# A change to a kernel

A Trainium2 kernel in Tile. Each change is traced through the code before it is run; then its result is given, and at the end why.

## The inputs

From the reference program:

~~~python
D_MODEL = 1024
BATCH = 1
SEQ = 1024
DEPTH = 2
DEC_BATCH = 8
DEC_SEQ = 1
PAST_LEN = 8192
PAGE_SIZE = 128
N_EVEN = (DEPTH + 1) // 2
N_ODD = DEPTH // 2
EPS = 1e-6
A_WIDTH = D_MODEL
A_HEAD_DIM = 64
A_HEADS = A_WIDTH // A_HEAD_DIM
A_GROUPS = 2
A_STATE = 128
A_CONV = 4
A_CONV_DIM = A_WIDTH + 2 * A_GROUPS * A_STATE
SSD_CHUNK = 128
B_WIDTH = D_MODEL
B_CHUNK = 128
B_GROUPS = B_WIDTH // 128
C_WIDTH = D_MODEL
C_CONV = 31
D_WIDTH = D_MODEL
D_HEADS = 16
D_BLOCK = D_WIDTH // D_HEADS
D_CONV = 4
LRU_C = 8.0
EVEN_IN = 2 * A_WIDTH + 2 * A_GROUPS * A_STATE + A_HEADS + 3 * B_WIDTH
EVEN_MIX = A_WIDTH + B_WIDTH
EVEN_SPLITS = [A_WIDTH, A_WIDTH + A_CONV_DIM, A_WIDTH + A_CONV_DIM + A_HEADS,
               A_WIDTH + A_CONV_DIM + A_HEADS + B_WIDTH,
               A_WIDTH + A_CONV_DIM + A_HEADS + 2 * B_WIDTH]
ODD_IN = 3 * C_WIDTH + 2 * D_WIDTH
ODD_MIX = C_WIDTH + D_WIDTH
ODD_SPLITS = [C_WIDTH, 2 * C_WIDTH, 3 * C_WIDTH, 3 * C_WIDTH + D_WIDTH]
~~~

The reference program's inputs, by name, type and shape:

~~~text
x_prompt: float32 [1, 1024, 1024]
x_sample: float32 [8, 1, 1024]
state_ssm: float32 [1, 8, 16, 64, 128]
state_ssd_conv: float32 [1, 8, 3, 1536]
state_ccv: float32 [1, 8, 30, 1024]
state_lru_conv: float32 [1, 8, 3, 1024]
state_lru: float32 [1, 8, 1024]
norm_even: float32 [1, 1024]
w_in_even: float32 [1, 1024, 5648]
ssd_conv_w: float32 [1, 4, 1536]
ssd_conv_b: float32 [1, 1536]
ssd_dt_bias: float32 [1, 16]
ssd_a_log: float32 [1, 16]
ssd_d: float32 [1, 16]
ssd_norm: float32 [1, 1024]
gmlp_ln_g: float32 [1, 1024]
gmlp_ln_b: float32 [1, 1024]
gmlp_w_s: float32 [1, 8, 128, 128]
gmlp_b_s: float32 [1, 8, 128]
w_out_even: float32 [1, 2048, 1024]
norm_odd: float32 [1, 1024]
w_in_odd: float32 [1, 1024, 5120]
ccv_w: float32 [1, 31, 1024]
ccv_b: float32 [1, 1024]
ccv_ln_g: float32 [1, 1024]
ccv_ln_b: float32 [1, 1024]
lru_conv_w: float32 [1, 4, 1024]
lru_conv_b: float32 [1, 1024]
lru_wa: float32 [1, 16, 64, 64]
lru_ba: float32 [1, 1024]
lru_wx: float32 [1, 16, 64, 64]
lru_bx: float32 [1, 1024]
lru_lambda: float32 [1, 1024]
w_out_odd: float32 [1, 2048, 1024]
final_norm: float32 [1024]
~~~

## The kernel

This version passes the check below.

~~~python
from contextlib import ExitStack
import concourse.bass as bass
import concourse.tile as tile
from concourse import mybir
from concourse._compat import with_exitstack
from concourse.masks import make_identity
F32 = mybir.dt.float32
F32R = mybir.dt.float32r
AF = mybir.ActivationFunctionType
OP = mybir.AluOpType
P = 128
L = 1024
NS = 8
NT = L + NS
CH = NT // 3
NB = 8
NC = 8
EPS = 1e-6
WPRI = 700
NTAG = {"xy": 8, "bc": 4, "S": 1, "xx": 2, "ce": 1, "cb": 2, "ld": 2, "ws": 2, "mt": 4}
RELU_ACT = 4
TPRI = 60
CPRI = 4000
LPRI = 200
PROW = {}
_r = 0
for _n, _k in (("ssd_norm", 1), ("gmlp_ln_g", 1), ("gmlp_ln_b", 1), ("norm_odd", 1), ("ccv_w", 31), ("ccv_b", 1),
               ("ccv_ln_g", 1), ("ccv_ln_b", 1), ("lru_conv_w", 4), ("lru_conv_b", 1), ("lru_ba", 1), ("lru_bx", 1),
               ("lru_lambda", 1), ("ssd_d", 1), ("ssd_a_log", 1), ("ssd_conv_w", 4), ("ssd_conv_b", 1)):
    PROW[_n] = _r
    _r += _k
PR_ALL = _r
PROW["bc_w"] = _r
PROW["bc_b"] = _r + 4
PR_BC = _r + 5
S_SSD, S_LRUC, S_LRU, S_BC = 0, 24, 48, 56
SR_ALL, SR_BC = 56, 80
@with_exitstack
def tile_trunk(ctx, tc, a, o):
    nc = tc.nc
    V, S, T, G, SY = nc.vector, nc.scalar, nc.tensor, nc.gpsimd, nc.sync
    cp = ctx.enter_context(tc.tile_pool(name="cp", bufs=1))
    wp = ctx.enter_context(tc.tile_pool(name="wp", bufs=2))
    hp = ctx.enter_context(tc.tile_pool(name="hp", bufs=1))
    sp = ctx.enter_context(tc.tile_pool(name="sp", bufs=2))
    pp = ctx.enter_context(tc.tile_pool(name="pp", bufs=1, space=bass.MemoryType.PSUM))
    dp = ctx.enter_context(tc.tile_pool(name="dp", bufs=1, space=bass.MemoryType.DRAM))
    def blk(tag, name, shape=None, dt=F32):
        return hp.tile(shape or [P, NT], dt, name=name, tag=tag, bufs=NTAG[tag])
    def bank(tag, name):
        return pp.tile([P, 512], F32, name=name, tag=tag, bufs=4 if tag == "mm" else 2)
    def dram(name, shape):
        return dp.tile(shape, F32, name=name, tag=name, bufs=1)
    def rowt(name):
        return sp.tile([38, P], F32, name=name, tag="rows", bufs=2)
    def rowb(src, off, n, parts=P):
        return bass.AP(tensor=src.tensor, offset=src.offset + off, ap=[[0, parts], [1, n]])
    def tok(c):
        return (P, c * P) if c < 8 else (NS, L)
    ident = cp.tile([P, P], F32, name="ident")
    make_identity(nc, ident)
    tri = cp.tile([P, P], F32, name="tri")
    one1 = cp.tile([P, 1], F32, name="one1")
    V.memset(one1, 1.0)
    ones = one1.to_broadcast([P, P])
    one1r = cp.tile([P, 1], F32R, name="one1r")
    V.tensor_copy(one1r, one1)
    onesr = one1r.to_broadcast([P, P])
    V.memset(tri, 1.0)
    G.affine_select(out=tri, in_=tri, pattern=[[1, P]], compare_op=OP.is_ge, fill=0.0, base=0, channel_multiplier=-1)
    epsc = cp.tile([P, 1], F32, name="epsc")
    V.memset(epsc, EPS)
    S.activation(sp.tile([P, 1], F32, name="pre", tag="xst"), epsc, AF.Sqrt)
    hnh = cp.tile([P, NB, NT], F32R, name="hnh")
    hnl = cp.tile([P, NB, NT], F32R, name="hnl")
    hn = [(hnh[:, k, :], hnl[:, k, :]) for k in range(NB)]
    def load_w(src, name, tags=None, pri=WPRI):
        with tc.high_priority(pri):
            raw = wp.tile([P, NB, P], F32, name="wr_" + name, tag="wr")
            SY.dma_start(raw, src.rearrange("(k p) c -> p k c", p=P))
            if tags is None:
                wh = wp.tile([P, NB, P], F32R, name="wh_" + name, tag="wh")
                wl = wp.tile([P, NB, P], F32R, name="wl_" + name, tag="wl")
            else:
                wh = blk(tags[0], "wh_" + name, [P, NB, P], F32R)
                wl = blk(tags[1], "wl_" + name, [P, NB, P], F32R)
            S.copy(wh, raw)
            V.tensor_sub(wl, raw, wh.bitcast(F32))
        return wh, wl
    def chunk(w, xs, c, name, evac, k0=0):
        wh, wl = w
        ps = bank("mm", f"mm_{name}_{c if isinstance(c, int) else c[0]}")
        cs = slice(c * CH, (c + 1) * CH) if isinstance(c, int) else slice(*c)
        out = ps[:, :cs.stop - cs.start]
        for i in range(NB):
            k = (i + k0) % NB
            xh, xl = xs[k]
            T.matmul(out, wh[:, k, :], xh[:, cs], start=i == 0, stop=False)
            T.matmul(out, wh[:, k, :], xl[:, cs], start=False, stop=False)
            T.matmul(out, wl[:, k, :], xh[:, cs], start=False, stop=i == NB - 1)
        evac(out, cs)
    def unit(src, xs, name, evac, k0=0):
        w = load_w(src, name)
        for c in range(3):
            chunk(w, xs, c, name, evac, k0)
    def split(src, h, l):
        S.copy(h, src)
        V.tensor_sub(l, src, h.bitcast(F32))
    def act_evac(dst, func, **kw):
        def f(ps, cs):
            S.activation(dst[:, cs], ps, func, **kw)
        return f
    def copy_evac(dst):
        def f(ps, cs):
            S.copy(dst[:, cs], ps)
        return f
    def windows(lo, width):
        out = []
        for w in range(0, width, P):
            m = min(P, width - w)
            out.append((lo + w + m - P, P - m, w))
        return out
    def rstd_bcast(R, s, n, lo, width, name):
        win = windows(lo, width)
        ps = bank("sA", "nst_" + name)
        for i, (w0, _, _) in enumerate(win):
            T.matmul(ps[:, i:i + 1], s[:, w0:w0 + P], one1, start=True, stop=True)
        st = sp.tile([P, 9], F32, name="st_" + name, tag="nst")[:, :len(win)]
        S.activation(st, ps[:, :len(win)], AF.Sqrt, bias=epsc, scale=1.0 / n)
        V.reciprocal(st, st)
        for q in range(0, len(win), 4):
            ps = bank("sA", f"nb_{name}{q}")
            end = 0
            for i in range(q, min(len(win), q + 4)):
                _, i0, w = win[i]
                end = w + P - i0
                T.matmul(ps[:, w - q * P:end - q * P], st[:, i:i + 1].to_broadcast([P, P]), ident[:, i0:], start=True, stop=True)
            S.copy(R[:, lo + q * P:lo + end], ps[:, :end - q * P])
        return R
    def ones_sum(src, width, name, tags):
        h, l = (blk(t, f"s{i}_" + name, [P, width], F32R) for i, t in zip("hl", tags))
        split(src, h, l)
        out = []
        for q in range(0, width, CH):
            ps = bank("sA", f"sum_{name}{q}")[:, :CH]
            T.matmul(ps, onesr, h[:, q:q + CH], start=True, stop=False)
            T.matmul(ps, onesr, l[:, q:q + CH], start=False, stop=True)
            out.append((slice(q, q + CH), ps))
        return out
    def rstd_wide(R, s, n, name, tags):
        for cs, ps in ones_sum(s, NT, name, tags):
            S.activation(R[:, cs], ps, AF.Sqrt, bias=epsc, scale=1.0 / n)
            V.reciprocal(R[:, cs], R[:, cs])
        return R
    x_p, x_s = a["x_prompt"][0], a["x_sample"].rearrange("b t d -> (b t) d")
    w_in_e, w_out_e = a["w_in_even"][0], a["w_out_even"][0]
    w_in_o, w_out_o = a["w_in_odd"][0], a["w_out_odd"][0]
    ZC, XC, DTC, UC, VC, GC = 0, 1024, 2560, 2576, 3600, 4624
    GAC, GBC, GCC, XDC, GDC = 0, 1024, 2048, 3072, 4096
    xts, ws = [], []
    for c in range(9):
        n = P if c < 8 else NS
        xt = blk("xy" if c < 8 else "ws", f"xt{c}", [P, L])
        SY.dma_start(xt[:n], x_p[c * P:(c + 1) * P] if c < 8 else x_s)
        xts.append(xt)
        if c == 0:
            gb = blk("ws", "gb", [P, L])
            SY.dma_start(gb, rowb(a["norm_even"], 0, L))
        if c in (2, 3):
            col = XC + 1024 + (c - 2) * 256
            ws.append(load_w(w_in_e[:, col:col + P], "BC"[c - 2] + "0", None, 0))
    rws = [blk("cb", "rw_B0"), blk("cb", "rw_C0")]
    def bc_chunk(c):
        for i in range(2):
            chunk(ws[i], hn, c, "BC"[i] + "0", copy_evac(rws[i]))
    def x_norm(c):
        n = P if c < 8 else NS
        xt = xts[c]
        xn = blk("mt", f"xn{c}", [P, L])
        st = sp.tile([P, 1], F32, name=f"xst{c}", tag="xst")
        S.activation(xn[:n], xt[:n], AF.Square, accum_out=st[:n])
        S.activation(st[:n], st[:n], AF.Sqrt, bias=epsc[:n], scale=1.0 / L)
        V.reciprocal(st[:n], st[:n])
        V.scalar_tensor_tensor(xn[:n], xt[:n], st[:n], gb[:n], op0=OP.mult, op1=OP.mult)
        for q in range(2):
            ps = bank(("sA", "sB")[q], f"xnT{c}{q}")
            for i in range(4):
                j = q * 4 + i
                T.transpose(ps[:, i * P:i * P + n], xn[:n, j * P:(j + 1) * P], ident[:n, :n])
            src = ps.rearrange("p (i t) -> p i t", i=4)[:, :, :n]
            dh = hnh[:, q * 4:q * 4 + 4, c * P:c * P + n]
            S.copy(dh, src)
            V.tensor_sub(hnl[:, q * 4:q * 4 + 4, c * P:c * P + n], src, dh.bitcast(F32))
    res0 = dram("res0", [NB, P, NT])
    def keep_x(cs):
        for c in cs:
            n = P if c < 8 else NS
            xo = blk("ld", f"xo{c}", [P, NB, P])
            for q in range(2):
                ps = bank("mm" if c == 0 else "sB", f"xT{c}{q}")
                for i in range(4):
                    j = q * 4 + i
                    T.transpose(ps[:, i * P:i * P + n], xts[c][:n, j * P:(j + 1) * P], ident[:n, :n])
                S.copy(xo[:, q * 4:q * 4 + 4, :n], ps.rearrange("p (i t) -> p i t", i=4)[:, :, :n])
            SY.dma_start(res0[:, :, c * P:c * P + n].rearrange("j p t -> p j t"), xo[:, :, :n])
    for c in range(9):
        x_norm(c)
        if c == 0:
            keep_x((0,))
    pc = cp.tile([P, NB, PR_BC], F32, name="pc")
    sc = cp.tile([P, NB, SR_BC], F32, name="sc")
    def pcol(name, j, k=0):
        return pc[:, j, PROW[name] + k:PROW[name] + k + 1]
    def load_params():
        pr = blk("bc", "pr", [P, L])
        hrow = sp.tile([2, 16], F32, name="hrow", bufs=1)
        SY.dma_start(hrow[0:1], a["ssd_d"])
        SY.dma_start(hrow[1:2], a["ssd_a_log"])
        for name, r in PROW.items():
            if name in ("bc_w", "bc_b", "ssd_d", "ssd_a_log"):
                continue
            src = a[name]
            if name == "ssd_conv_w":
                SY.dma_start(pr[r:r + 4], src[0, :, :L])
                SY.dma_start(pr[PROW["bc_w"]:PROW["bc_w"] + 4, :512], src[0, :, L:])
            elif name == "ssd_conv_b":
                SY.dma_start(pr[r:r + 1], src[:, :L])
                SY.dma_start(pr[PROW["bc_b"]:PROW["bc_b"] + 1, :512], src[:, L:])
            elif len(src.shape) == 3:
                SY.dma_start(pr[r:r + src.shape[1]], src[0])
            else:
                SY.dma_start(pr[r:r + 1], src)
        hexp = blk("bc", "hexp", [2, 16, 64])
        V.tensor_copy(hexp, hrow[:, :, None].to_broadcast([2, 16, 64]))
        SY.dma_start(pr[PROW["ssd_d"]:PROW["ssd_d"] + 2], hexp.rearrange("p h e -> p (h e)"))
        sr = blk("bc", "sr", [P, L])
        ssc = a["state_ssd_conv"][0].rearrange("b k c -> (b k) c")
        SY.dma_start(sr[S_SSD:S_SSD + 24], ssc[:, :L])
        SY.dma_start(sr[S_LRUC:S_LRUC + 24], a["state_lru_conv"][0].rearrange("b k c -> (b k) c"))
        SY.dma_start(sr[S_LRU:S_LRU + 8], a["state_lru"][0])
        SY.dma_start(sr[S_BC:S_BC + 24, :512], ssc[:, L:])
        for t, dst, rb, ra in ((pr, pc, PR_BC, PR_ALL), (sr, sc, SR_BC, SR_ALL)):
            for q in range(2):
                R = rb if q == 0 else ra
                ps = bank("sA", f"pct{rb}{q}")
                for i in range(4):
                    j = q * 4 + i
                    T.transpose(ps[:, i * P:i * P + R], t[:R, j * P:(j + 1) * P], ident[:R, :R])
                V.tensor_copy(dst[:, q * 4:q * 4 + 4, :R], ps.rearrange("p (i t) -> p i t", i=4)[:, :, :R])
    def tail_rows(t, lo, n, name, *outs):
        ps = bank("sA", "tl_" + name)
        T.transpose(ps[:n, :P], t[:, lo:lo + n], ident)
        rows = rowt("rows_" + name)
        S.copy(rows[:n], ps[:n, :P])
        i = 0
        for dst in outs:
            m = dst.shape[0]
            SY.dma_start(dst, rows[i:i + m])
            i += m
    def conv4(rw, dst, w, bcol, srow, j):
        pw, pb = PROW[w], PROW[bcol]
        col = lambda k: pc[:, j, pw + k:pw + k + 1]
        S.activation(dst, rw, AF.Identity, bias=pc[:, j, pb:pb + 1], scale=col(3))
        st = sc[:, j, srow:srow + 24].rearrange("p (b k) -> p k b", k=3)
        for k in range(3):
            V.scalar_tensor_tensor(dst[:, L:], st[:, k, :], col(k), dst[:, L:], op0=OP.mult, op1=OP.add)
        for k in range(3):
            d = 3 - k
            V.scalar_tensor_tensor(dst[:, d:L], rw[:, :L - d], col(k), dst[:, d:L], op0=OP.mult, op1=OP.add)
    def x_post(rw, col, j, bc, dst, name):
        conv4(rw, dst, "bc_w" if bc else "ssd_conv_w", "bc_b" if bc else "ssd_conv_b", S_BC if bc else S_SSD, j)
        S.activation(dst, dst, AF.Silu)
        tail_rows(rw, L - 3, 11, name, o["ssd_conv_prompt"][0, 0, :, col:col + P], o["ssd_conv_sample"][0, :, 2, col:col + P])
    def x_unit(col, j, bc, dst, name):
        rw = blk("mt", f"rw_{name}")
        unit(w_in_e[:, XC + col:XC + col + P], hn, name, copy_evac(rw))
        x_post(rw, col, j, bc, dst, name)
    Bm, Cm, xy = [None, None], [None, None], [None] * 8
    bcs = dram("bcs", [4, NS, P])
    def b_unit(g):
        Bm[g] = blk("bc", f"B{g}")
        x_unit(1024 + g * P, g, True, Bm[g], f"B{g}")
    def c_unit(g):
        Cm[g] = blk("bc", f"C{g}")
        x_unit(1280 + g * P, 2 + g, True, Cm[g], f"C{g}")
    def bc_rows(g):
        ps = bank("sA", f"bcs{g}")
        T.transpose(ps[:NS, :P], Bm[g][:, L:], ident)
        T.transpose(ps[:NS, P:2 * P], Cm[g][:, L:], ident)
        for i in range(2):
            t = rowt(f"bcr{g}{i}")
            S.copy(t[:NS], ps[:NS, i * P:(i + 1) * P])
            SY.dma_start(bcs[2 * g + i], t[:NS])
    def xj(j):
        xy[j] = blk("xy", f"x{j}")
        x_unit(j * P, j, False, xy[j], f"x{j}")
    load_params()
    Bm[0], Cm[0] = blk("bc", "B0"), blk("bc", "C0")
    for c in range(3):
        bc_chunk(c)
    x_post(rws[0], 1024, 0, True, Bm[0], "B0")
    x_post(rws[1], 1280, 2, True, Cm[0], "C0")
    dt = cp.tile([P, 144], F32, name="dt")
    dA = cp.tile([P, 128], F32, name="dA")
    csv = cp.tile([P, 128], F32, name="csv")
    dec = cp.tile([P, 128], F32, name="dec")
    dtot = cp.tile([P, 128], F32, name="dtot")
    sel = cp.tile([32, 16], F32, name="sel")
    dtb = cp.tile([P, 16], F32, name="dtb")
    ea = cp.tile([P, 16], F32, name="ea")
    csd = dram("csd", [8, 16, P])
    def softplus(dst, t, n, name):
        tm = blk("ld", "spt_" + name, [P, 4, n])
        e, s, s2, p = (tm[:, i, :] for i in range(4))
        V.scalar_tensor_tensor(e, t, -1.0, t, op0=OP.mult, op1=OP.max)
        S.activation(e, e, AF.Exp, scale=-1.0)
        V.tensor_scalar(s, e, 2.0, None, op0=OP.add)
        V.reciprocal(s, s)
        V.tensor_mul(s, s, e)
        V.tensor_mul(s2, s, s)
        V.tensor_scalar(p, s2, 1.0 / 15.0, None, op0=OP.mult)
        for q in (13.0, 11.0, 9.0, 7.0, 5.0, 3.0):
            V.scalar_tensor_tensor(p, p, 1.0 / q, s2, op0=OP.add, op1=OP.mult)
        V.scalar_tensor_tensor(p, p, 1.0, s, op0=OP.add, op1=OP.mult)
        V.tensor_scalar(e, t, 0.0, None, op0=OP.max)
        V.scalar_tensor_tensor(dst, p, 2.0, e, op0=OP.mult, op1=OP.add)
    def dt_unit():
        draw = blk("mt", "draw", [32, NT])
        with tc.high_priority(WPRI):
            raw = wp.tile([P, NB, 16], F32, name="wr_dt", tag="wr")
            SY.dma_start(raw, w_in_e[:, DTC:DTC + 16].rearrange("(k p) c -> p k c", p=P))
            whl = wp.tile([P, NB, 32], F32R, name="wh_dt", tag="wh")
            S.copy(whl[:, :, :16], raw)
            V.tensor_sub(whl[:, :, 16:], raw, whl[:, :, :16].bitcast(F32))
        for c in range(3):
            ps = bank("mm", f"mm_dt{c}")
            cs = slice(c * CH, (c + 1) * CH)
            for k, (xh, xl) in enumerate(hn):
                T.matmul(ps[:32, :CH], whl[:, k, :], xh[:, cs], start=k == 0, stop=False)
                T.matmul(ps[:16, :CH], whl[:, k, :16], xl[:, cs], start=False, stop=k == NB - 1)
            S.copy(draw[:, cs], ps[:32, :CH])
        V.tensor_add(sel, ident[:32, :16], ident[:32, 16:32])
        SY.dma_start(dtb, rowb(a["ssd_dt_bias"], 0, 16))
        ear = blk("mt", "ear", [P, 16])
        SY.dma_start(ear, rowb(a["ssd_a_log"], 0, 16))
        S.activation(ea, ear, AF.Exp)
        ps = bank("sA", "dtT")
        T.matmul(ps[:, 128:144], draw[:, :P], sel, start=True, stop=True)
        for c in range(9):
            n, lo = tok(c)
            T.matmul(ps[:n, c * 16:(c + 1) * 16], draw[:, lo:lo + n], sel, start=True, stop=True)
        dtr = blk("ld", "dtr", [P, 144])
        V.tensor_add(dtr.rearrange("p (c h) -> p c h", h=16), ps[:, :144].rearrange("p (c h) -> p c h", h=16),
                     dtb[:, None, :].to_broadcast([P, 9, 16]))
        softplus(dt, dtr, 144, "dt")
        V.scalar_tensor_tensor(dA.rearrange("p (c h) -> p c h", h=16), dt[:, :128].rearrange("p (c h) -> p c h", h=16),
                               -1.0, ea[:, None, :].to_broadcast([P, 8, 16]), op0=OP.mult, op1=OP.mult)
        ps = bank("sA", "cs")
        T.matmul(ps[:, :128], tri, dA, start=True, stop=True)
        T.matmul(ps[:, 128:256], ones, dA, start=True, stop=True)
        V.tensor_copy(csv, ps[:, :128])
        V.tensor_sub(dec, ps[:, 128:256], csv)
        S.activation(dec, dec, AF.Exp)
        S.activation(dtot, ps[:, 128:256], AF.Exp)
        csT = blk("ld", "csT", [16, 8, P])
        for q in range(2):
            ps = bank("sA", f"csT{q}")
            for i in range(4):
                c = q * 4 + i
                T.matmul(ps[:16, i * P:(i + 1) * P], dA[:, c * 16:(c + 1) * 16], tri, start=True, stop=True)
            S.copy(csT[:, q * 4:q * 4 + 4, :], ps[:16].rearrange("p (i t) -> p i t", i=4))
        SY.dma_start(csd.rearrange("c h l -> h c l"), csT)
    st2 = blk("S", "st2", [P, 2, 512])
    def ssd_group(g):
        h0 = g * 8
        st = st2[:, g, :]
        for c in range(NC):
            cs = slice(c * P, (c + 1) * P)
            tg = f"{g}_{c}"
            hs = c * 16 + h0
            cb_b = blk("cb", "csb" + tg, [P, 8, P])
            SY.dma_start(cb_b, rowb(csd, (c * 16 + h0) * P, 8 * P).rearrange("p (h l) -> p h l", h=8))
            px = bank("sB", "px" + tg)
            for i in range(4):
                T.transpose(px[:, i * P:(i + 1) * P], xy[g * 4 + i][:, cs], ident)
            x0 = sp.tile([P, 8, 64], F32, name="x0" + tg, tag="x0", bufs=1)
            V.tensor_mul(x0, px.rearrange("p (h e) -> p h e", h=8), dt[:, hs:hs + 8, None].to_broadcast([P, 8, 64]))
            x1 = blk("xx", "x1" + tg, [P, 2, 8, 64], F32R)
            pd = bank("sB", "pd" + tg)
            V.tensor_mul(pd.rearrange("p (h e) -> p h e", h=8), x0, dec[:, hs:hs + 8, None].to_broadcast([P, 8, 64]))
            xh, xl = (x1[:, i].rearrange("p h e -> p (h e)") for i in range(2))
            split(pd, xh, xl)
            pb = bank("sB", "pb" + tg)
            T.transpose(pb[:, :P], Bm[g][:, cs], ident)
            T.matmul(pb[:, P:2 * P], Bm[g][:, cs], Cm[g][:, cs], start=True, stop=True)
            bth, btl = (sp.tile([P, P], F32R, name=f"bt{i}" + tg, tag="bt" + i, bufs=1) for i in "hl")
            split(pb[:, :P], bth, btl)
            cbm = sp.tile([P, P], F32, name="cbm" + tg, tag="cbm", bufs=1)
            V.tensor_mul(cbm, pb[:, P:2 * P], tri)
            if c:
                ce = blk("ce", "ce" + tg, [P, 8, P])
                S.activation(ce, cb_b, AF.Exp)
                V.tensor_mul(ce, ce, Cm[g][:, None, cs].to_broadcast([P, 8, P]))
            for h in range(8):
                if h < RELU_ACT:
                    S.activation(cb_b[:, h, :], cb_b[:, h, :], AF.Relu, bias=csv[:, hs + h:hs + h + 1], scale=-1.0)
                else:
                    V.tensor_scalar(cb_b[:, h, :], cb_b[:, h, :], csv[:, hs + h:hs + h + 1], 0.0, op0=OP.subtract, op1=OP.min)
            if RELU_ACT:
                S.activation(cb_b[:, :RELU_ACT], cb_b[:, :RELU_ACT], AF.Exp, scale=-1.0)
            if RELU_ACT < 8:
                S.activation(cb_b[:, RELU_ACT:], cb_b[:, RELU_ACT:], AF.Exp)
            V.tensor_mul(cb_b, cb_b, cbm[:, None, :].to_broadcast([P, 8, P]))
            py = bank("sB", "py" + tg)
            for h in range(8):
                r0 = (h % 2) * 64
                dst = py[r0:r0 + 64, (h // 2) * P:(h // 2 + 1) * P]
                T.matmul(dst, x0[:, h, :], cb_b[:, h, :], start=True, stop=c == 0)
                if c:
                    T.matmul(dst, st[:, h * 64:(h + 1) * 64], ce[:, h, :], start=False, stop=True)
            for i in range(4):
                j = g * 4 + i
                V.scalar_tensor_tensor(xy[j][:, cs], xy[j][:, cs], pcol("ssd_d", j), py[:, i * P:(i + 1) * P],
                                       op0=OP.mult, op1=OP.add)
            pn = bank("sB", "pn" + tg)
            T.matmul(pn, bth, xh, start=True, stop=False)
            T.matmul(pn, bth, xl, start=False, stop=False)
            T.matmul(pn, btl, xh, start=False, stop=True)
            if c == 0:
                S.copy(st, pn)
            else:
                s3 = st.rearrange("p (h e) -> p h e", h=8)
                V.tensor_mul(s3, s3, dtot[:, hs:hs + 8, None].to_broadcast([P, 8, 64]))
                V.tensor_add(st, st, pn)
            yield
        pf = bank("sB", f"pf{g}")
        for i in range(4):
            T.transpose(pf[:, i * P:(i + 1) * P], st[:, i * P:(i + 1) * P], ident)
        so = blk("cb", f"so{g}", [P, 4, P])
        S.copy(so, pf.rearrange("p (i n) -> p i n", i=4))
        SY.dma_start(o["ssm_prompt"][0, 0, h0:h0 + 8].rearrange("(i h) p n -> (h p) i n", h=2), so)
    dtc = cp.tile([P, NB, NS], F32, name="dtc")
    dAc = cp.tile([P, NB, NS], F32, name="dAc")
    def sample_dt():
        ps = bank("sA", "dtc")
        dx = blk("ld", "dx", [NS, NS, 16])
        V.tensor_mul(dx, ident[:NS, :NS, None].to_broadcast([NS, NS, 16]), dt[:NS, None, 128:144].to_broadcast([NS, NS, 16]))
        T.matmul(ps[:, :P], ones[:NS], dx.rearrange("p b h -> p (b h)"), start=True, stop=True)
        bc = ps[:, :P].rearrange("p (b j e) -> p e j b", b=NS, e=2)
        for e in range(2):
            V.tensor_copy(dtc[e * 64:(e + 1) * 64], bc[e * 64:(e + 1) * 64, e])
        eac = sp.tile([P, NB], F32, name="eac", bufs=1)
        S.activation(eac, pc[:, :, PROW["ssd_a_log"]], AF.Exp)
        V.scalar_tensor_tensor(dAc, dtc, -1.0, eac[:, :, None].to_broadcast([P, NB, NS]), op0=OP.mult, op1=OP.mult)
        S.activation(dAc, dAc, AF.Exp)
    def ssd_sample(g):
        bb = blk("xx", f"bb{g}", [P, NS, P])
        SY.dma_start(bb, rowb(bcs, 2 * g * NS * P, NS * P).rearrange("p (b n) -> p b n", b=NS))
        cb = blk("xx", f"cbb{g}", [P, NS, P])
        SY.dma_start(cb, rowb(bcs, (2 * g + 1) * NS * P, NS * P).rearrange("p (b n) -> p b n", b=NS))
        for i in range(4):
            j = g * 4 + i
            h = blk("cb", f"h0_{j}", [P, NS, P])
            SY.dma_start(h, a["state_ssm"][0, :, 2 * j:2 * j + 2].rearrange("b h p n -> (h p) b n"))
            xd = sp.tile([P, 2, NS], F32, name=f"xds{j}", tag="xds")
            V.tensor_mul(xd[:, 0], xy[j][:, L:], dtc[:, j, :])
            V.tensor_mul(h, h, dAc[:, j, :, None].to_broadcast([P, NS, P]))
            t = blk("ce", f"hb{j}", [P, NS, P])
            V.tensor_mul(t, bb, xd[:, 0, :, None].to_broadcast([P, NS, P]))
            V.tensor_add(h, h, t)
            SY.dma_start(o["ssm_sample"][0, :, 2 * j:2 * j + 2].rearrange("b h p n -> (h p) b n"), h)
            V.tensor_mul(t, h, cb)
            V.tensor_reduce(xd[:, 1], t, axis=mybir.AxisListType.X, op=OP.add)
            V.scalar_tensor_tensor(xy[j][:, L:], xy[j][:, L:], pcol("ssd_d", j), xd[:, 1], op0=OP.mult, op1=OP.add)
            yield
    vd = dram("vd", [NB, P, NB, P])
    vsd = dram("vsd", [NS, L])
    bst = blk("ws", "bst", [P, NB, NB, 6])
    mv = cp.tile([P, NB, 2], F32, name="mv")
    vsT = cp.tile([P, NB, NS], F32, name="vsT")
    def v_unit(j):
        t = blk("mt", f"vg{j}")
        unit(w_in_e[:, VC + j * P:VC + (j + 1) * P], hn, f"v{j}", copy_evac(t))
        S.activation(t, t, AF.Gelu_apprx_tanh)
        return lambda: v_post(j, t)
    def v_post(j, t):
        stg = blk("mt", f"vstg{j}", [P, NB, P])
        for q in range(2):
            ps = bank("sA", f"vT{j}{q}")
            for i in range(4):
                c = q * 4 + i
                T.transpose(ps[:, i * P:(i + 1) * P], t[:, c * P:(c + 1) * P], ident)
            S.copy(stg[:, q * 4:q * 4 + 4, :], ps.rearrange("p (i t) -> p i t", i=4))
        for c in range(8):
            V.bn_stats(bst[:, c, j, :], stg[:, c, :])
        SY.dma_start(vd[j], stg)
        ps = bank("sA", f"vTs{j}")
        T.transpose(ps[:NS, :P], t[:, L:], ident)
        r = rowt(f"vsr{j}")
        S.copy(r[:NS], ps[:NS, :P])
        SY.dma_start(vsd[:, j * P:(j + 1) * P], r[:NS])
    def v_norm():
        for c in range(8):
            V.bn_aggr(mv[:, c, :], bst[:, c].rearrange("p j s -> p (j s)"))
        S.activation(mv[:, :, 1], mv[:, :, 1], AF.Sqrt, bias=epsc)
        V.reciprocal(mv[:, :, 1], mv[:, :, 1])
        vs = blk("mt", "vs", [NS, L])
        SY.dma_start(vs, vsd)
        b2 = sp.tile([NS, 2, 6], F32, name="vsb", bufs=1)
        for q in range(2):
            V.bn_stats(b2[:, q, :], vs[:, q * 512:(q + 1) * 512])
        m2 = sp.tile([NS, 2], F32, name="vsm", bufs=1)
        V.bn_aggr(m2, b2.rearrange("p q s -> p (q s)"))
        S.activation(m2[:, 1:2], m2[:, 1:2], AF.Sqrt, bias=epsc[:NS])
        V.reciprocal(m2[:, 1:2], m2[:, 1:2])
        V.tensor_scalar(vs, vs, m2[:, 0:1], m2[:, 1:2], op0=OP.subtract, op1=OP.mult)
        ps = bank("sA", "vsT")
        for j in range(8):
            T.transpose(ps[:, j * NS:(j + 1) * NS], vs[:, j * P:(j + 1) * P], ident[:NS, :NS])
        V.tensor_copy(vsT, ps[:, :64].rearrange("p (j b) -> p j b", j=NB))
        lgb = blk("mt", "lgb", [NS, L])
        SY.dma_start(lgb, rowb(a["gmlp_ln_g"], 0, L, NS))
        V.tensor_mul(vs, lgb, vs)
        lbb = blk("mt", "lbb", [NS, L])
        SY.dma_start(lbb, rowb(a["gmlp_ln_b"], 0, L, NS))
        V.tensor_add(vs, vs, lbb)
        SY.dma_start(o["gmlp_v_sample"].rearrange("a b t d -> (a b t) d"), vs)
    w00 = cp.tile([P, NB], F32, name="w00")
    gw = cp.tile([P, NB], F32, name="gw")
    mixw = {}
    def mix_weights():
        wsr = blk("ld", "wsr", [P, NB, P])
        SY.dma_start(wsr, a["gmlp_w_s"][0].rearrange("g t s -> t g s"))
        wsT = blk("ws", "wsT", [P, NB, P])
        for q in range(2):
            ps = bank("sA", f"wsT{q}")
            for i in range(4):
                T.transpose(ps[:, i * P:(i + 1) * P], wsr[:, q * 4 + i, :], ident)
            V.tensor_mul(wsT[:, q * 4:q * 4 + 4, :], ps.rearrange("p (i t) -> p i t", i=4),
                         tri[:, None, :].to_broadcast([P, 4, P]))
        bsb = blk("ld", "bsb", [P, NB, P])
        SY.dma_start(bsb, rowb(a["gmlp_b_s"], 0, L).rearrange("p (g t) -> p g t", g=NB))
        biasT = blk("ws", "biasT", [P, NB, P])
        for q in range(2):
            ps = bank("sA", f"rs{q}")
            T.matmul(ps, ones, wsT[:, q * 4:q * 4 + 4, :].rearrange("p g t -> p (g t)"), start=True, stop=True)
            for i in range(4):
                g = q * 4 + i
                V.scalar_tensor_tensor(biasT[:, g, :], ps[:, i * P:(i + 1) * P], pcol("gmlp_ln_b", g), bsb[:, g, :],
                                       op0=OP.mult, op1=OP.add)
        SY.dma_start(w00, bass.AP(tensor=a["gmlp_w_s"].tensor, offset=a["gmlp_w_s"].offset, ap=[[0, P], [P * P, NB]]))
        V.tensor_mul(gw, w00, pc[:, :, PROW["gmlp_ln_g"]])
        mixw["w"], mixw["b"] = wsT, biasT
    mbd = dram("mbd", [NB, P, NT])
    def u_unit(g):
        u = blk("mt", f"u{g}")
        unit(w_in_e[:, UC + g * P:UC + (g + 1) * P], hn, f"u{g}", copy_evac(u))
        S.activation(u, u, AF.Gelu_apprx_tanh)
        vl = blk("ld", f"vl{g}", [P, NB, P])
        SY.dma_start(vl, vd[g])
        for c in range(8):
            V.tensor_scalar(vl[:, c, :], vl[:, c, :], mv[:, c, 0:1], mv[:, c, 1:2], op0=OP.subtract, op1=OP.mult)
        return u, vl
    def g_unit(g, u, vl):
        wsT, biasT = mixw["w"], mixw["b"]
        s = blk("mt", f"sg{g}")
        unit(w_in_e[:, GC + g * P:GC + (g + 1) * P], hn, f"g{g}", act_evac(s, AF.Silu))
        V.tensor_mul(u, u, s)
        for q in range(2):
            ps = bank("sA", f"mx{g}{q}")
            for i in range(4):
                T.matmul(ps[:, i * P:(i + 1) * P], vl[:, q * 4 + i, :], wsT[:, g, :], start=True, stop=True)
            V.scalar_tensor_tensor(s[:, q * 512:(q + 1) * 512].rearrange("p (i t) -> p i t", i=4),
                                   ps.rearrange("p (i t) -> p i t", i=4), pcol("gmlp_ln_g", g),
                                   biasT[:, g:g + 1, :].to_broadcast([P, 4, P]), op0=OP.mult, op1=OP.add)
        V.scalar_tensor_tensor(s[:, L:], vsT[:, g, :], gw[:, g:g + 1], biasT[:, g, 0:1].to_broadcast([P, NS]),
                               op0=OP.mult, op1=OP.add)
        V.tensor_mul(u, u, s)
        SY.dma_start(mbd[g], u)
    dt_unit()
    for j in range(4):
        xj(j)
    sample_dt()
    bc_rows(0)
    def after(gens):
        while gens:
            try:
                next(gens[0])
                return
            except StopIteration:
                gens.pop(0)
    def run(seq, gens):
        post = None
        for f, *args in seq:
            nxt = f(*args)
            if post:
                post()
            post = nxt
            after(gens)
        if post:
            post()
    gens = [ssd_group(0)]
    run([(keep_x, range(1, 9)), (v_unit, 0), (b_unit, 1), (v_unit, 1), (c_unit, 1), (xj, 4), (v_unit, 2), (xj, 5), (v_unit, 3), (xj, 6),
         (v_unit, 4), (xj, 7)], gens)
    while gens:
        after(gens)
    bc_rows(1)
    gens = [ssd_group(1), ssd_sample(0), ssd_sample(1)]
    run([(v_unit, 5), (v_unit, 6), (v_unit, 7)], gens)
    v_norm()
    mix_weights()
    SY.dma_start(o["ssd_conv_sample"][0, :, 0:2, :], a["state_ssd_conv"][0, :, 1:3, :])
    SY.dma_start(o["ccv_sample"][0, :, 0:29, :], a["state_ccv"][0, :, 1:30, :])
    SY.dma_start(o["lru_conv_sample"][0, :, 0:2, :], a["state_lru_conv"][0, :, 1:3, :])
    for g in range(8):
        u, vl = u_unit(g)
        after(gens)
        g_unit(g, u, vl)
        after(gens)
    while gens:
        after(gens)
    def z_unit(j):
        t = blk("mt", f"sz{j}")
        unit(w_in_e[:, ZC + j * P:ZC + (j + 1) * P], hn, f"z{j}", act_evac(t, AF.Silu))
        V.tensor_mul(xy[j], xy[j], t)
        S.activation(t, xy[j], AF.Square)
        return t
    atags = (("bc", "xx"), ("bc", "xx"), ("bc", "ce"), ("bc", "ws"))
    dtags = (("mt", "xx"), ("mt", "xx"), ("mt", "ld"), ("mt", "ld"))
    def pair(tags, i, name):
        return blk(tags[i][0], "h_" + name, dt=F32R), blk(tags[i][1], "l_" + name, dt=F32R)
    def reload(src, dst, tag, name):
        t = blk(tag, name)
        SY.dma_start(t, src)
        split(t, *dst)
    def gated(j, R):
        V.scalar_tensor_tensor(xy[j], xy[j], pcol("ssd_norm", j), R, op0=OP.mult, op1=OP.mult)
    mb, ma = [None] * 8, [None] * 8
    for g in range(2):
        acc = None
        for i in range(4):
            t = z_unit(g * 4 + i)
            if acc is None:
                acc = t
            else:
                V.tensor_add(acc, acc, t)
            if g == 1:
                mb[i] = pair(atags, i, f"mb{i}")
                reload(mbd[i], mb[i], "ld", f"mbl{i}")
        if g == 0:
            R = rstd_wide(blk("mt", f"R{g}"), acc, 512, f"ga{g}", ("cb", "cb"))
            for j in range(4):
                gated(j, R)
    for i in range(4):
        mb[4 + i] = hn[i]
        reload(mbd[4 + i], mb[4 + i], "ld", f"mbl{4 + i}")
    late = {}
    def ob_full(j, t):
        SY.dma_start(res1[j], t)
        if j == 1:
            late["R"] = rstd_wide(blk("mt", "R1"), acc, 512, "ga1", ("mt", "mt"))
        elif 2 <= j < 6:
            i = j - 2
            gated(4 + i, late["R"])
            ma[4 + i] = hn[4 + i]
            split(xy[4 + i], *ma[4 + i])
    def out_pass(w, row0, mixes, res, name, dst, k0=0, extra=(), full=None, part=None, cuts=(0, 1, 2)):
        nb = NB - (len(extra) + 2 if extra else 0)
        def prep(j, tags=None, pri=WPRI):
            wt = load_w(w[row0:row0 + L, j * P:(j + 1) * P], f"{name}{j}", tags, pri)
            t = dst(j)
            SY.dma_start(t, res[j])
            def evac(ps, cs):
                V.tensor_add(t[:, cs], ps, t[:, cs])
            return wt, t, evac
        for j in range(nb):
            wt, t, evac = prep(j)
            for c in range(3):
                chunk(wt, mixes, c, f"{name}{j}", evac, k0)
            full(j, t)
        us = [prep(j, (None, None, *extra)[j - nb]) for j in range(nb, NB)]
        for c in cuts if us else ():
            for i, (wt, t, evac) in enumerate(us):
                chunk(wt, mixes, c, f"{name}{nb + i}", evac, k0)
            part(c, [(nb + i, t) for i, (_, t, _) in enumerate(us)])
    res1, res2, res3 = (dram(f"res{i}", [NB, P, NT]) for i in (1, 2, 3))
    def store_to(dst):
        return lambda j, t: SY.dma_start(dst[j], t)
    out_pass(w_out_e, 1024, mb, res0, "ob", lambda j: blk("cb", f"rb{j}"), full=ob_full)
    for i in range(4):
        ma[i] = pair(atags, i, f"ma{i}")
        split(xy[i], *ma[i])
    xT2 = [None] * NB
    nrm = {}
    def xdst(j):
        xT2[j] = blk("xy", f"x2_{j}")
        return xT2[j]
    def oa_full(j, t):
        SY.dma_start(res2[j], t)
        sq = blk("mt", f"sq{j}")
        S.activation(sq, t, AF.Square)
        if j == 0:
            nrm["acc"] = sq
        else:
            V.tensor_add(nrm["acc"], nrm["acc"], sq)
    a_cuts = ((0, 392), (392, 776), (776, NT))
    half = lambda i, n: slice(i % 2 * (NT // 2), i % 2 * (NT // 2) + n)
    def oa_part(c, ts):
        lo, hi = c
        cs, w = slice(lo, hi), hi - lo
        acc = nrm["acc"]
        if lo == 0:
            nrm["sq"] = blk("mt", "sqp")
        for i, (j, t) in enumerate(ts):
            sq = nrm["sq"][:, half(i, w)]
            S.activation(sq, t[:, cs], AF.Square)
            V.tensor_add(acc[:, cs], acc[:, cs], sq)
            if hi == NT:
                SY.dma_start(res2[j], t)
        if lo == 0:
            nrm["R"] = blk("mt", "Rodd")
            nrm["tmp"] = blk("mt", "hntmp")
        R = nrm["R"]
        rstd_bcast(R, acc, 1024, lo, w, f"odd{lo}")
        for j in range(NB):
            tmp = nrm["tmp"][:, half(j, w)]
            V.scalar_tensor_tensor(tmp, xT2[j][:, cs], pcol("norm_odd", j), R[:, cs], op0=OP.mult, op1=OP.mult)
            split(tmp, hnh[:, j, cs], hnl[:, j, cs])
    out_pass(w_out_e, 0, ma, res1, "oa", xdst, 4, (("ld", "ld"), ("S", "ws")), oa_full, oa_part, a_cuts)
    ccd = dram("ccd", [4, P, NT])
    cs_t = {}
    mdd = dram("mdd", [NB, P, NT])
    cvec = cp.tile([P, NB, 2], F32, name="cvec")
    nl = sp.tile([P, NB], F32, name="nl", bufs=1)
    V.tensor_scalar(nl, pc[:, :, PROW["lru_lambda"]], -1.0, None, op0=OP.mult)
    spl = sp.tile([P, NB], F32, name="spl", bufs=1)
    softplus(spl, nl, NB, "lam")
    V.tensor_scalar(cvec[:, :, 0], spl, -8.0, None, op0=OP.mult)
    V.tensor_scalar(cvec[:, :, 1], spl, 8.0, None, op0=OP.mult)
    gwt = blk("S", "gwt", [P, 2, NB, 64])
    for m, wn in enumerate(("lru_wa", "lru_wx")):
        src = a[wn][0].rearrange("(j e) i o -> e i j o", e=2)
        for e in range(2):
            SY.dma_start(gwt[e * 64:(e + 1) * 64, m], src[e])
    def gates(j, xc, r, gi):
        rows = [slice(e * 64, (e + 1) * 64) for e in range(2)]
        pgs = [[bank(tag, f"gt{j}{c}{e}") for e in range(2)] for c, tag in enumerate(("mm", "sB", "sA"))]
        for c in range(3):
            cs = slice(c * CH, (c + 1) * CH)
            for m in range(2):
                for e in range(2):
                    T.matmul(pgs[c][e][rows[e ^ m], :CH], gwt[rows[e], m, j, :], xc[rows[e], cs], start=True, stop=True)
        for m, (t, bn) in enumerate(((r, "lru_ba"), (gi, "lru_bx"))):
            for c in range(3):
                cs = slice(c * CH, (c + 1) * CH)
                for e in range(2):
                    S.activation(t[rows[e], cs], pgs[c][e][rows[e ^ m], :CH], AF.Sigmoid, bias=pcol(bn, j)[rows[e]])
    def c_block(j, mid):
        sb = blk("xy", f"gl{j}")
        wb = load_w(w_in_o[:, GBC + j * P:GBC + (j + 1) * P], f"gb{j}")
        wa = load_w(w_in_o[:, GAC + j * P:GAC + (j + 1) * P], f"ga{j}")
        eb = act_evac(sb, AF.Sigmoid)
        def ea_(ps, cs):
            V.tensor_mul(sb[:, cs], ps, sb[:, cs])
        if j == 0:
            for c in range(3):
                chunk(wb, hn, c, f"gb{j}", eb)
                chunk(wa, hn, c, f"ga{j}", ea_)
        else:
            for c in range(3):
                chunk(wb, hn, c, f"gb{j}", eb)
            mid()
            for c in range(3):
                chunk(wa, hn, c, f"ga{j}", ea_)
        js = slice(j * P, (j + 1) * P)
        tail_rows(sb, L - 30, 38, f"cc{j}", o["ccv_prompt"][0, 0, :, js], o["ccv_sample"][0, :, 29, js])
        conv31(j, sb)
    def conv31(j, gl):
        w = lambda k: pcol("ccv_w", j, k)
        c = blk("bc", f"c{j}")
        S.activation(c, gl, AF.Identity, bias=pcol("ccv_b", j), scale=w(30))
        rows = blk("ce", f"ccs{j}", [120, 2, P])
        SY.dma_start(rows, a["state_ccv"][0, :, :, j * P:(j + 1) * P].rearrange("(i b) k c -> (b k) i c", i=2))
        ps = bank("sB", f"ccsT{j}")
        for i in range(2):
            T.transpose(ps[:, i * 120:(i + 1) * 120], rows[:, i, :], ident[:120, :120])
        pr_ = blk("ce", f"ccp{j}", [P, NS, 30])
        V.tensor_mul(pr_, ps[:, :240].rearrange("p (b k) -> p b k", k=30),
                     pc[:, j:j + 1, PROW["ccv_w"]:PROW["ccv_w"] + 30].to_broadcast([P, NS, 30]))
        rd = sp.tile([P, NS], F32, name=f"ccr{j}", tag="ccr")
        V.tensor_reduce(rd, pr_, axis=mybir.AxisListType.X, op=OP.add)
        V.tensor_add(c[:, L:], c[:, L:], rd)
        with tc.high_priority(-CPRI):
            for k in range(29, -1, -1):
                d = 30 - k
                V.scalar_tensor_tensor(c[:, d:L], gl[:, :L - d], w(k), c[:, d:L], op0=OP.mult, op1=OP.add)
        cs_t[j] = c
        if j == 0:
            cs_t["acc"] = blk("ws", "cacc")
            S.copy(cs_t["acc"], c)
        else:
            V.tensor_add(cs_t["acc"], cs_t["acc"], c)
        if j < 4:
            SY.dma_start(ccd[j], c)
    def d_block(j):
        js = slice(j * P, (j + 1) * P)
        rw = blk("mt", f"rwd{j}")
        unit(w_in_o[:, XDC + j * P:XDC + (j + 1) * P], hn, f"xd{j}", copy_evac(rw))
        tail_rows(rw, L - 3, 11, f"lc{j}", o["lru_conv_prompt"][0, 0, :, js], o["lru_conv_sample"][0, :, 2, js])
        xc = blk("mt", f"xc{j}")
        conv4(rw, xc, "lru_conv_w", "lru_conv_b", S_LRUC, j)
        sgd = blk("ld", f"sgd{j}")
        unit(w_in_o[:, GDC + j * P:GDC + (j + 1) * P], hn, f"gd{j}", act_evac(sgd, AF.Silu))
        return lambda: d_post(j, js, rw, xc, sgd)
    def d_post(j, js, rw, xc, sgd):
        gi = blk("xx", f"gi{j}")
        gates(j, xc, rw, gi)
        r = rw
        V.tensor_mul(gi, gi, xc)
        av = xc
        S.activation(av, r, AF.Exp, scale=cvec[:, j, 0:1])
        S.activation(r, r, AF.Tanh, scale=cvec[:, j, 1:2])
        hv = blk("mt", f"hv{j}")
        S.activation(hv, av, AF.Square)
        V.scalar_tensor_tensor(r, hv, 1.0, r, op0=OP.add, op1=OP.mult)
        S.activation(r, r, AF.Sqrt)
        V.tensor_mul(gi, gi, r)
        V.tensor_tensor_scan(hv[:, :L], av[:, :L], gi[:, :L], 0.0, op0=OP.mult, op1=OP.add)
        V.tensor_mul(hv[:, L:], av[:, L:], sc[:, j, S_LRU:S_LRU + NS])
        V.tensor_add(hv[:, L:], hv[:, L:], gi[:, L:])
        with tc.high_priority(-LPRI):
            tail_rows(hv, L - 1, 9, f"lh{j}", o["lru_prompt"][0, :, js], o["lru_sample"][0, :, js])
        V.tensor_mul(hv, hv, sgd)
        SY.dma_start(mdd[j], hv)
    post = lambda: None
    for j in range(NB):
        c_block(j, post)
        post = d_block(j)
    sgc, md, mc = [], [None] * 8, [None] * 8
    for j in range(NB):
        t = blk("xy" if j < 7 else "S", f"sgc{j}")
        unit(w_in_o[:, GCC + j * P:GCC + (j + 1) * P], hn, f"gc{j}", act_evac(t, AF.Silu))
        if j == 0:
            post()
        sgc.append(t)
        if j >= 4:
            i = j - 4
            md[i] = pair(dtags, i, f"md{i}")
            reload(mdd[i], md[i], "cb", f"mdl{i}")
    for i in range(4):
        md[4 + i] = hn[i]
        reload(mdd[4 + i], md[4 + i], "cb", f"mdl{4 + i}")
    mean = cs_t["acc"]
    for cs, ps in ones_sum(mean, NT, "cln", ("xy", "ce")):
        S.activation(mean[:, cs], ps, AF.Copy, scale=1.0 / L)
    var = None
    for i, j in enumerate((4, 5, 6, 7, 0, 1, 2, 3)):
        t = blk(("xy", "ce")[i % 2], f"cq{j}")
        if j < 4:
            SY.dma_start(t, ccd[j])
            V.tensor_sub(t, t, mean)
            S.activation(t, t, AF.Square)
        else:
            V.tensor_sub(cs_t[j], cs_t[j], mean)
            S.activation(t, cs_t[j], AF.Square)
        if var is None:
            var = blk("ws", "cvar")
            S.copy(var, t)
        else:
            V.tensor_add(var, var, t)
    rstd = rstd_wide(var, var, L, "var", ("xy", "ce"))
    for j in (4, 5, 6, 7, 0, 1, 2, 3):
        if j < 4:
            t = blk("bc", f"cr{j}")
            SY.dma_start(t, ccd[j])
            V.tensor_sub(t, t, mean)
        else:
            t = cs_t[j]
        V.tensor_mul(t, t, rstd)
        S.activation(t, t, AF.Silu, bias=pcol("ccv_ln_b", j), scale=pcol("ccv_ln_g", j))
        V.tensor_mul(sgc[j], sgc[j], t)
        if j >= 4:
            mc[j] = hn[j]
            split(sgc[j], *mc[j])
    out_pass(w_out_o, 1024, md, res2, "od", lambda j: blk("cb", f"rd{j}"), full=store_to(res3))
    for j in range(4):
        mc[j] = pair(dtags, j, f"mc{j}")
        split(sgc[j], *mc[j])
    fb = blk("ws", "fb", [P, L])
    SY.dma_start(fb, rowb(a["final_norm"], 0, L))
    xT3 = [None] * NB
    def x3dst(j):
        xT3[j] = blk("xy", f"x3_{j}")
        return xT3[j]
    fin = {}
    def final_half(c, q, early=False):
        n, lo = tok(c)
        if q == 0:
            fin[c] = (blk(("ce", "S", "ws")[c % 3], f"y{c}", [P, L]),
                      sp.tile([P, 3], F32, name=f"fst{c}", tag="fst", bufs=3), [])
        y, st, pss = fin[c]
        qs = slice(q * 512, (q + 1) * 512)
        ps = bank({2: "mm", 5: "sB", 7: "sB", 1: "sB", 4: "sB"}.get(c, "sA"), f"fT{c}{q}")
        for i in range(4):
            T.transpose(ps[:n, i * P:(i + 1) * P], xT3[q * 4 + i][:, lo:lo + n], ident)
        S.activation(y[:n, qs], ps[:n], AF.Square, accum_out=st[:n, q:q + 1])
        if early:
            V.tensor_mul(y[:n, qs], ps[:n], fb[:n, qs])
            ps = None
        pss.append(ps)
    def final_tok(c, parts=1):
        n, lo = tok(c)
        y, st, pss = fin[c]
        dst = o["y_prompt"][0, lo:lo + n] if c < 8 else o["y_sample"].rearrange("b t d -> (b t) d")
        V.tensor_add(st[:n, 2:3], st[:n, 0:1], st[:n, 1:2])
        S.activation(st[:n, 2:3], st[:n, 2:3], AF.Sqrt, bias=epsc[:n], scale=1.0 / L)
        V.reciprocal(st[:n, 2:3], st[:n, 2:3])
        for q in range(2):
            qs = slice(q * 512, (q + 1) * 512)
            if pss[q] is None:
                S.activation(y[:n, qs], y[:n, qs], AF.Copy, scale=st[:n, 2:3])
            else:
                V.scalar_tensor_tensor(y[:n, qs], pss[q][:n], st[:n, 2:3], fb[:n, qs], op0=OP.mult, op1=OP.mult)
            if parts == 2:
                SY.dma_start(dst[:, qs], y[:n, qs])
        if parts == 1:
            SY.dma_start(dst, y[:n])
    cuts = ((640, NT), (0, 384), (384, 640))
    toks = ((8, 5, 6, 7), (0, 1, 2), (3, 4))
    def oc_part(c, ts):
        i = cuts.index(c)
        for t in toks[i]:
            if i < 2:
                final_half(t, 0)
            with tc.high_priority(TPRI if i == 2 else 0):
                final_half(t, 1)
            final_tok(t, 1 + (i == 2))
        if i == 1:
            for t in toks[2]:
                final_half(t, 0, True)
    out_pass(w_out_o, 0, mc, res3, "oc", x3dst, 4, (("bc", "bc"), ("bc", "bc")), lambda j, t: None, oc_part, cuts)
_INS = ['x_prompt', 'x_sample', 'state_ssm', 'state_ssd_conv', 'state_ccv', 'state_lru_conv', 'state_lru',
        'norm_even', 'w_in_even', 'ssd_conv_w', 'ssd_conv_b', 'ssd_dt_bias', 'ssd_a_log', 'ssd_d', 'ssd_norm',
        'gmlp_ln_g', 'gmlp_ln_b', 'gmlp_w_s', 'gmlp_b_s', 'w_out_even',
        'norm_odd', 'w_in_odd', 'ccv_w', 'ccv_b', 'ccv_ln_g', 'ccv_ln_b',
        'lru_conv_w', 'lru_conv_b', 'lru_wa', 'lru_ba', 'lru_wx', 'lru_bx', 'lru_lambda', 'w_out_odd', 'final_norm']
_OUTS = [('y_prompt', (1, 1024, 1024)), ('y_sample', (8, 1, 1024)), ('ssm_prompt', (1, 1, 16, 64, 128)),
         ('ssm_sample', (1, 8, 16, 64, 128)), ('ssd_conv_prompt', (1, 1, 3, 1536)), ('ssd_conv_sample', (1, 8, 3, 1536)),
         ('gmlp_v_sample', (1, 8, 1, 1024)), ('ccv_prompt', (1, 1, 30, 1024)), ('ccv_sample', (1, 8, 30, 1024)),
         ('lru_conv_prompt', (1, 1, 3, 1024)), ('lru_conv_sample', (1, 8, 3, 1024)), ('lru_prompt', (1, 1, 1024)),
         ('lru_sample', (1, 8, 1024))]
def kernel(**inputs):
    import numpy as np
    import concourse.bacc as bacc
    from concourse.bass_utils import run_bass_kernel_spmd
    nc = bacc.Bacc("TRN2", target_bir_lowering=False, num_devices=1)
    arrays, a, o = {}, {}, {}
    for name in _INS:
        v = np.ascontiguousarray(inputs[name])
        arrays[f"in_{name}_dram"] = v
        src = nc.dram_tensor(f"in_{name}_dram", v.shape, mybir.dt.from_np(v.dtype), kind="ExternalInput").ap()
        a[name] = src.rearrange("(o d) -> o d", o=1) if len(v.shape) == 1 else src
    for i, (name, shape) in enumerate(_OUTS):
        o[name] = nc.dram_tensor(f"out_{i}_dram", shape, F32, kind="ExternalOutput").ap()
    with tile.TileContext(nc, schedule_with_timeline_sim=True) as tc:
        tile_trunk(tc, a, o)
    r = run_bass_kernel_spmd(nc, [arrays], core_ids=[0])
    return tuple(r.results[0][f"out_{i}_dram"] for i in range(len(_OUTS)))
~~~

## The check

Each version is built for the chip and then run in the instruction-level simulator with its race detector on. The run must end, and the outputs must be finite and agree with the reference within bounds. A version can fail by a data race, a semaphore race, a deadlock, NaN or inf, wrong values, a read of memory that it has not written, or a refusal by the build. The simulator fills memory that was never written with NaN and refuses most reads of bytes that still belong to an earlier tile. Tile gives a tile its slot at its first write; tiles of one tag take their slots in the order in which the code first writes them, while other ready work may be reordered; a deadlock over slots is found when the kernel is built.

## Change 1, to the kernel above

~~~diff
--- before.py
+++ after.py
@@ -305,7 +305,6 @@
     csv = cp.tile([P, 128], F32, name="csv")
     dec = cp.tile([P, 128], F32, name="dec")
     dtot = cp.tile([P, 128], F32, name="dtot")
-    sel = cp.tile([32, 16], F32, name="sel")
     dtb = cp.tile([P, 16], F32, name="dtb")
     ea = cp.tile([P, 16], F32, name="ea")
     csd = dram("csd", [8, 16, P])
@@ -325,33 +324,30 @@
         V.tensor_scalar(e, t, 0.0, None, op0=OP.max)
         V.scalar_tensor_tensor(dst, p, 2.0, e, op0=OP.mult, op1=OP.add)
     def dt_unit():
-        draw = blk("mt", "draw", [32, NT])
         with tc.high_priority(WPRI):
             raw = wp.tile([P, NB, 16], F32, name="wr_dt", tag="wr")
             SY.dma_start(raw, w_in_e[:, DTC:DTC + 16].rearrange("(k p) c -> p k c", p=P))
             whl = wp.tile([P, NB, 32], F32R, name="wh_dt", tag="wh")
             S.copy(whl[:, :, :16], raw)
             V.tensor_sub(whl[:, :, 16:], raw, whl[:, :, :16].bitcast(F32))
-        for c in range(3):
-            ps = bank("mm", f"mm_dt{c}")
-            cs = slice(c * CH, (c + 1) * CH)
-            for k, (xh, xl) in enumerate(hn):
-                T.matmul(ps[:32, :CH], whl[:, k, :], xh[:, cs], start=k == 0, stop=False)
-                T.matmul(ps[:16, :CH], whl[:, k, :16], xl[:, cs], start=False, stop=k == NB - 1)
-            S.copy(draw[:, cs], ps[:32, :CH])
-        V.tensor_add(sel, ident[:32, :16], ident[:32, 16:32])
         SY.dma_start(dtb, rowb(a["ssd_dt_bias"], 0, 16))
         ear = blk("mt", "ear", [P, 16])
         SY.dma_start(ear, rowb(a["ssd_a_log"], 0, 16))
         S.activation(ea, ear, AF.Exp)
-        ps = bank("sA", "dtT")
-        T.matmul(ps[:, 128:144], draw[:, :P], sel, start=True, stop=True)
+        ps = bank("mm", "mm_dt")
         for c in range(9):
             n, lo = tok(c)
-            T.matmul(ps[:n, c * 16:(c + 1) * 16], draw[:, lo:lo + n], sel, start=True, stop=True)
+            o0 = c * 32
+            for k, (xh, xl) in enumerate(hn):
+                T.matmul(ps[:n, o0:o0 + 32], xh[:, lo:lo + n], whl[:, k, :], start=k == 0, stop=False)
+                T.matmul(ps[:n, o0:o0 + 16], xl[:, lo:lo + n], whl[:, k, :16], start=False, stop=k == NB - 1)
         dtr = blk("ld", "dtr", [P, 144])
-        V.tensor_add(dtr.rearrange("p (c h) -> p c h", h=16), ps[:, :144].rearrange("p (c h) -> p c h", h=16),
-                     dtb[:, None, :].to_broadcast([P, 9, 16]))
+        d3 = dtr.rearrange("p (c h) -> p c h", h=16)
+        p3 = ps[:, :288].rearrange("p (c h) -> p c h", h=32)
+        V.memset(dtr[:, 128:], 0.0)
+        for n, cs in ((P, slice(0, 8)), (NS, slice(8, 9))):
+            V.tensor_add(d3[:n, cs], p3[:n, cs, :16], dtb[:n, None, :].to_broadcast([n, cs.stop - cs.start, 16]))
+            V.tensor_add(d3[:n, cs], d3[:n, cs], p3[:n, cs, 16:])
         softplus(dt, dtr, 144, "dt")
         V.scalar_tensor_tensor(dA.rearrange("p (c h) -> p c h", h=16), dt[:, :128].rearrange("p (c h) -> p c h", h=16),
                                -1.0, ea[:, None, :].to_broadcast([P, 8, 16]), op0=OP.mult, op1=OP.mult)
~~~

### Trace

1. The diff, hunk by hunk.
- Hunk 1: removes `sel`, a [32, 16] tile of pool `cp`.
- Hunk 2a: removes `draw` (tag "mt"), three "mm" banks `mm_dt{c}`, their matmuls and `S.copy`, and the `V.tensor_add` into `sel`.
- Hunk 2b: bank "sA" `dtT` becomes bank "mm" `mm_dt`. Nine accumulation groups are added, with `hn` slices stationary and `whl` moving, at columns `c*32`.
- Hunk 2c: `dtr` is filled by a memset and four adds reading PSUM through `p3`.

2. Removed names. `sel` and `draw` were used only in lines the hunk removes. The waits that go with them ordered `draw` and `sel` before the `dtT` matmuls, and those matmuls are removed too.

3. Slots. Tag "mt" (4 slots) loses one tile, and `ear` is the only "mt" tile left in `dt_unit`. Tag "mm" (4 slots) goes from three tiles to one. That tile is held until the four adds finish. The adds need `dtb`, loaded by `SY.dma_start(dtb, ...)`, and an "ld" slot for `dtr`. The only earlier "ld" tile is `xo0`, released by its store to `res0`. `softplus` then takes the second slot for `spt_dt`, and `csT` waits for one of the two to be released, which needs nothing downstream. Does the memset, now the first write of `dtr`, take the slot early enough to block something? It holds one of two slots, and no "ld" tile stands between `xo0` and `dtr` in code order. No cycle forms.

4. Shapes, by hand. `whl` is [128, 8, 32].
- c=0: n=128, lo=0, output `ps[:128, 0:32]`, stationary [128, 128], moving [128, 32]. The second matmul writes `ps[:128, 0:16]`.
- c=4: lo=512, columns 128..160 and 128..144.
- c=7: lo=896, columns 224..256.
- c=8: n=8, lo=1024, token columns 1024..1032 = NT, output `ps[:8, 256:288]`, stationary [128, 8].
The highest column is 288, under 512, so everything stays within one bank. Output partitions equal the stationary column count in each case.

5. Writers of the operands. `hnh` and `hnl` are written by `x_norm(c)` for c = 0..8 over `c*P:c*P+n`, which covers 0..1032, before `dt_unit()`. They are overwritten only much later, first by `reload(mbd[4 + i], ...)` into `hn[i]`, and Tile orders such writes after these reads. `whl[:, :, :16]` is written by `S.copy` and `whl[:, :, 16:]` by `V.tensor_sub`, both unchanged.

6. Written-bits. Nine groups share one bank, each opening with `start=k == 0`. Does a start damage another group? The Trainium skill, page "PSUM — Partial Sum Buffer", states that a starting matmul clears the bits, not the data, of the whole bank on the quadrants it writes, and that matmuls start and complete in program order.
- Group 0, k=0: the start clears the bits, writes 0..32 and sets those bits. The `xl` matmul then adds on 0..16. Trips k=1..7 add on both ranges.
- Group 1 starts only after all 16 matmuls of group 0 in the code. It clears group 0's bits and leaves its finished data.
- Group 8 clears quadrant 0 only and writes partitions 0..7.
No group is resumed after another has started, in the order written.

7. Can the scheduler interleave two groups? The groups write disjoint columns of one tile, and their inputs become ready in ascending c, since `x_norm` runs 0..8. All are traced at one priority level in code order. On the chip an interleave would drop partial sums and give wrong values. The Trainium skill does not say how the scheduler treats open groups in one bank. The printed lines give no cause for group c+1 to be ready while group c is not.

8. Arithmetic. Columns 0..16 of a group hold the sum over k of xh·wh + xl·wh, and columns 16..32 hold xh·wl. The old code formed the same two halves on partitions 0..16 and 16..32, and `sel` added them while transposing. The new code adds `p3[..., :16]`, `dtb` and `p3[..., 16:]`. The layout is token on the partition and `c*16 + h` on the free axis, as `dt[:, hs:hs + 8]` expects. `288 = 9 × 32` matches the `h=32` rearrange.

9. Reads of PSUM. The first pass reads `p3[:128, 0:8]`, columns 0..256 on all partitions, written by groups 0..7. The second reads `p3[:8, 8:9]`, columns 256..288 on partitions 0..7, written by group 8. Partitions 8..127 of those columns are never read. Each add has at most one PSUM input. VectorE is the only reader of the bank, and Tile serialises it against the TensorE writes to that bank.

10. Who writes `dtr[8:, 128:144]`, which `softplus(dt, dtr, 144, "dt")` reads on all 128 partitions? The old code filled it with the extra matmul into `ps[:, 128:144]`. Now `V.memset(dtr[:, 128:], 0.0)` does so, and the second pass overwrites rows 0..7 after it, an overlap Tile tracks. Softplus of 0: e = exp(0) = 1, s = 1/3, finite. The consumers use `dt[:NS, None, 128:144]` and `dt[:, :128]` only.

11. VectorE neighbours. The second add of each pass reads `d3` just written by the first and writes in place over the identical range. Tile supplies that same-engine wait. The SBUF operands `d3` and `dtb` both start at partition 0, so no quadrant mismatch arises.

12. Legality of float32r. Both operands of each new matmul are F32R tiles, produced by the same writes as before. Outputs start at partition 0, at even columns, with widths 32 and 16. The new shape is 8 stationary columns at c=8. The PSUM page of the Trainium skill notes that float32r matmuls force all four column groups, while the clearing still follows the written quadrants. An output starting at partition 0 fits that. It states no lower limit on the column count, so a refusal here is a small unknown and not something the printed lines show.

13. Space. SBUF shrinks by `sel`. Tag sizes are set by larger tiles, and PSUM stays at 4 + 2 + 2 = 8 banks.

14. Weighing. No certain fault was found. The residual risks, by order of meeting, are a build refusal of the 8-column float32r matmul, then an interleave of groups in `mm_dt`. The riskiest new access is `softplus` reading rows 8..127 of `dtr[:, 128:144]`, closed by `V.memset(dtr[:, 128:], 0.0)`. The version is expected to pass.

Verdict before the run: it passes the check (chance of passing: 80 in 100).

### Result

The version passed the check. It also gave the right result on a Trainium2 chip.

## Why change 1 passed

A near version read memory that it had not written, or went out of bounds:

~~~text
RuntimeError: Attempt to read data for psum tensor mm_dt_589 (id: 33) accessed memory that's potentially conflicting with
  - mm_B0_1_429 (line 51, id: 27)
~~~

From that version to this one:

~~~diff
--- before.py
+++ after.py
@@ -336,5 +336,5 @@
         S.activation(ea, ear, AF.Exp)
         ps = bank("mm", "mm_dt")
-        for c in (8, *range(8)):
+        for c in range(9):
             n, lo = tok(c)
             o0 = c * 32
@@ -345,6 +345,8 @@
         d3 = dtr.rearrange("p (c h) -> p c h", h=16)
         p3 = ps[:, :288].rearrange("p (c h) -> p c h", h=32)
-        V.tensor_add(d3, p3[:, :, :16], dtb[:, None, :].to_broadcast([P, 9, 16]))
-        V.tensor_add(d3, d3, p3[:, :, 16:])
+        V.memset(dtr[:, 128:], 0.0)
+        for n, cs in ((P, slice(0, 8)), (NS, slice(8, 9))):
+            V.tensor_add(d3[:n, cs], p3[:n, cs, :16], dtb[:n, None, :].to_broadcast([n, cs.stop - cs.start, 16]))
+            V.tensor_add(d3[:n, cs], d3[:n, cs], p3[:n, cs, 16:])
         softplus(dt, dtr, 144, "dt")
         V.scalar_tensor_tensor(dA.rearrange("p (c h) -> p c h", h=16), dt[:, :128].rearrange("p (c h) -> p c h", h=16),
~~~

The weak place is the last column block of bank `mm_dt`. For c = 8, `tok` gives n = `NS` = 8, so that group writes only `ps[:8, 256:288]`. Partitions 8..127 of those columns get no write under this tile's name.

The near version read `p3[:, :, :16]` and `p3[:, :, 16:]` over all 128 partitions and all nine blocks. Its message names `mm_dt_589` and `mm_B0_1_429`, an earlier tile of tag "mm". `chunk` writes such a tile over columns 0..344 (`CH` = 1032 // 3) on every partition, which covers 256..288. The message prints no range, but these are the only bytes of the two reads that no matmul of `mm_dt` writes. The loop order, which also differs, does not change which bytes are written.

The deciding rule comes from the check's text, confirmed by the message: the simulator refuses most reads of bytes that still belong to an earlier tile, this one among them.

The passing version holds because `for n, cs in ((P, slice(0, 8)), (NS, slice(8, 9))):` limits block 8 to `p3[:n, cs, ...]` with n = 8. That leaves `dtr[8:, 128:144]` unwritten by the adds, although `softplus(dt, dtr, 144, "dt")` reads it; `V.memset(dtr[:, 128:], 0.0)` fills it. The narrowed reads without the memset: not run. The kernel before the change was protected by the extra matmul into `ps[:, 128:144]`, which wrote all 128 partitions.

The trace in hindsight. Step 9 decided it: it matched each read of `p3` to the partitions its group writes. Step 10 closed the read by `softplus`. Step 14 ranked that read riskiest; the near version failed at step 9's PSUM read instead.

Steps 7 and 12 rested on scheduler and builder behaviour that is not printed. The build accepted the float32r matmul with 8 stationary columns. The right result on the chip shows that no accumulation group lost its partial sum in the schedule that was built; other schedules are not run.

To carry over. When matmul groups with different partition counts share one PSUM tile, compare each later read's partitions and columns with what each group writes. If the read is narrowed, check who fills the skipped rows of the destination before a full-height reader.
